# A change to a kernel

A Trainium2 kernel in Tile for eight cores. Each change is traced through the code before it is run; then its result is given, and at the end why.

## The inputs

From the reference program:

~~~python
D_MODEL = 1024
BATCH = 1
SEQ = 1024
DEPTH = 1
GRID_W = 64
CTX_LEN = 256
D_MIX = D_MODEL
D_SGU = D_MIX // 2
SGU_HEADS = 4
SGU_HEAD_DIM = D_SGU // SGU_HEADS
CHUNK = 128
D_LRU = D_MIX - D_SGU
LRU_HEADS = 8
LRU_HEAD_DIM = D_LRU // LRU_HEADS
CONV_W = 4
CONV_PAD = (1, 2)
RG_C = 8.0
N_EXPERTS = 16
EC_FACTOR = 2
D_EXPERT = 2048
N_MOD = 6
D_IN = 2 * D_SGU + 2 * D_LRU
EPS = 1e-6
kernel_name = "hybrid_sgu_rglru_ecmoe_dit"
_drawn_inputs = setup_float32
def setup_float32(seed: int = 0) -> dict:
    key = jax.random.key(0)
    ks = jax.random.split(key, 32)
    f32 = jnp.float32
    def nrm(k, shape, scale):
        return jax.random.normal(k, shape, f32) * scale
    a0 = jax.random.uniform(ks[20], (DEPTH, 2, D_LRU), f32, 0.9, 0.999)
    p = a0 ** (1.0 / RG_C)
    rg_lam = jnp.log(p) - jnp.log1p(-p)
    return {
        "x": nrm(ks[0], (BATCH, SEQ, D_MODEL), 1.0),
        "c": nrm(ks[1], (BATCH, D_MODEL), 1.0),
        "ctx": nrm(ks[2], (BATCH, CTX_LEN, D_MODEL), 1.0),
        "c_ctx": nrm(ks[3], (D_MODEL,), 1.0),
        "w_mod": nrm(ks[4], (DEPTH, D_MODEL, N_MOD * D_MODEL), 0.5 * D_MODEL ** -0.5),
        "b_mod": nrm(ks[5], (DEPTH, N_MOD * D_MODEL), 0.02),
        "norm1_g": 1.0 + nrm(ks[6], (DEPTH, D_MODEL), 0.02),
        "norm2_g": 1.0 + nrm(ks[7], (DEPTH, D_MODEL), 0.02),
        "w_in": nrm(ks[8], (DEPTH, D_MODEL, D_IN), D_MODEL ** -0.5),
        "sgu_g": 1.0 + nrm(ks[9], (DEPTH, D_SGU), 0.02),
        "sgu_w": nrm(ks[10], (DEPTH, SGU_HEADS, CHUNK, CHUNK), CHUNK ** -0.5),
        "sgu_b": 1.0 + nrm(ks[11], (DEPTH, SGU_HEADS, CHUNK), 0.02),
        "conv_w": nrm(ks[12], (DEPTH, CONV_W, D_LRU), CONV_W ** -0.5),
        "conv_b": nrm(ks[13], (DEPTH, D_LRU), 0.02),
        "rg_wa": nrm(ks[14], (DEPTH, 2, LRU_HEADS, LRU_HEAD_DIM, LRU_HEAD_DIM), LRU_HEAD_DIM ** -0.5),
        "rg_ba": nrm(ks[15], (DEPTH, 2, D_LRU), 0.02),
        "rg_wi": nrm(ks[16], (DEPTH, 2, LRU_HEADS, LRU_HEAD_DIM, LRU_HEAD_DIM), LRU_HEAD_DIM ** -0.5),
        "rg_bi": nrm(ks[17], (DEPTH, 2, D_LRU), 0.02),
        "rg_lam": rg_lam,
        "w_out": nrm(ks[18], (DEPTH, D_MIX, D_MODEL), D_MIX ** -0.5),
        "w_router": nrm(ks[19], (DEPTH, D_MODEL, N_EXPERTS), D_MODEL ** -0.5),
        "w1": nrm(ks[21], (DEPTH, N_EXPERTS, D_MODEL, D_EXPERT), D_MODEL ** -0.5),
        "w3": nrm(ks[22], (DEPTH, N_EXPERTS, D_MODEL, D_EXPERT), D_MODEL ** -0.5),
        "w2": nrm(ks[23], (DEPTH, N_EXPERTS, D_EXPERT, D_MODEL), D_EXPERT ** -0.5),
        "final_g": 1.0 + nrm(ks[24], (D_MODEL,), 0.02),
    }
def setup_float32(seed=0):
    import zlib
    import numpy as np
    out = dict(_drawn_inputs(seed))
    spreads = {}
    factors = {'norm1_g': 4.958,
     'norm2_g': 8.0,
     'sgu_g': 8.0,
     'sgu_b': 8.0,
     'rg_ba': 8.0,
     'rg_bi': 8.0,
     'final_g': 2.839}
    for name, (base, spread) in spreads.items():
        noise = np.random.default_rng([zlib.crc32(name.encode()), seed]).standard_normal(out[name].shape)
        drawn = base * np.exp(spread * noise) if base else spread * noise
        out[name] = __import__('jax').numpy.asarray(drawn.astype(out[name].dtype))
    for name, factor in factors.items():
        out[name] = (out[name] * factor).astype(out[name].dtype)
    return out
def setup_inputs():
    return {k: jnp.asarray(v).astype(jnp.bfloat16) for k, v in setup_float32(0).items()}
~~~

## The kernel

This version passes the check below.

~~~python
import ml_dtypes
import numpy as np
from concourse import bass, mybir
from concourse.replica_groups import get_cc_xor_peer_info
BF = mybir.dt.bfloat16
F32 = mybir.dt.float32
AF = mybir.ActivationFunctionType
ALU = mybir.AluOpType
AX = mybir.AxisListType
MESH = ("core_a", "core_b", "hbm")
RG = [list(range(8))]
EPS = 1e-6
NSLOT = 10
NLATE = 4
def input_shard_spec():
    return {
        "x": (None, MESH, None),
        "c": (None, MESH),
        "c_ctx": (MESH,),
        "w_mod": (None, MESH, None),
        "w1": (None, MESH, None, None),
        "w3": (None, MESH, None, None),
        "w2": (None, MESH, None, None),
    }
def _static_table():
    i = np.arange(128)
    ident = np.eye(128)
    iota = np.broadcast_to(i[None, :], (128, 128))
    later = -(i[None, :] <= i[:, None]).astype(np.float32)
    ones = np.ones((128, 128))
    return np.concatenate([ident, iota, later, ones], axis=1).astype(ml_dtypes.bfloat16)
def _core_table():
    t = np.zeros((8, 128, 68), np.float32)
    for r in range(8):
        t[r, :, 2 * r] = 1.0
        t[r, :, 16 + 2 * r + 1] = 1.0
        t[r, :, 32 + 7 + r] = 1.0
        t[r, :, 48 + 14 - r] = 1.0
        t[r, :, 64] = 0.0 if r == 0 else 1.0
        t[r, :, 65] = 0.0 if r == 7 else 1.0
    return t
def kernel(tc, ins, outs):
    nc = tc.nc
    out = outs[0]
    sync_dep = mybir.DependencyInfo(mybir.DependencyClass.Sync, mybir.DependencyReason.DATA)
    V, S, G, T = nc.vector, nc.scalar, nc.gpsimd, nc.tensor
    stat_d = nc.inline_tensor(_static_table(), name="stat_tab")
    core_d = nc.inline_tensor(_core_table(), name="core_tab")
    pid = nc.sync.partition_id()
    wpool_cm = tc.sbuf_pool(name="wts", bufs=1)
    wpool = wpool_cm.__enter__()
    cpool_cm = tc.sbuf_pool(name="keep", bufs=1)
    cp = cpool_cm.__enter__()
    ps_cm = tc.psum_pool(name="ps", bufs=6)
    pp = ps_cm.__enter__()
    def ps(shape=(128, 512), dt=F32):
        return pp.tile(list(shape), dt, name="ps", tag="ps", bufs=6)
    def acc(shape=(128, 512), dt=F32):
        return pp.tile(list(shape), dt, name="acc", tag="acc", bufs=2)
    def keep_warm(p, n, w=512):
        for _ in range(n):
            T.matmul(p[:, 0:w], lhsT=stat[:, 0:128], rhs=stat[:, 0:w], start=True, stop=True, skip_group_check=True)
    mix_cm = tc.sbuf_pool(name="mix", bufs=1)
    mp = mix_cm.__enter__()
    issued = []
    def wdma(o, i, q=nc.sync):
        d = q.dma_start(out=o, in_=i)
        if len(issued) >= 4:
            tc.add_manual_dep(d.ins, issued[-4].ins.name, sync_dep, reason="stream depth")
        issued.append(d)
    ms = tc.manual_schedule(engines={mybir.EngineType.PE, mybir.EngineType.Activation, mybir.EngineType.DVE, mybir.EngineType.Pool})
    ms.__enter__()
    t2 = dict(tag="t2", bufs=8)
    f5 = dict(tag="f5", bufs=6)
    hd = [slice(0, 4), slice(4, 8)]
    m1a = mp.tile([128, 8, 32], F32, name="m1a")
    m2a = mp.tile([128, 8, 32], F32, name="m2a")
    sall = mp.tile([128, 8, 32], F32, name="sall")
    h2a = cp.tile([128, 8, 1024], BF, name="h2a")
    ac = cp.tile([128, 8, 2], F32, name="ac")
    col = tc.collective(replica_groups=RG, shared_outs=[m1a[:], m2a[:], sall[:], h2a[:], ac[:]], sems=6)
    cc = col.__enter__()
    fg = cp.tile([128, 1024], BF, name="fg")
    eps_t = cp.tile([128, 2], F32, name="eps_t")
    V.memset(eps_t[:], EPS)
    half = cp.tile([128, 1], F32, name="half")
    V.memset(half[:], -0.5)
    ss = mp.tile([128, 2], F32, name="ss")
    V.memset(ss[:], 1.0)
    bd = mp.tile([128, 2, 8, 128], BF, name="bd")
    V.memset(bd[:], 0.0)
    AAH = mp.tile([128, 2, 8, 16], F32, name="AAH")
    Z = mp.tile([128, 8, 160], F32, name="Z")
    V.memset(Z[:], 0.0)
    Xp = mp.tile([128, 4, 169], BF, name="Xp")
    V.memset(Xp[:], 0.0)
    wm = mp.tile([128, 2048], BF, name="wm", tag="t4", bufs=1)
    warm = cp.tile([128, 2], F32, name="warm")
    S.activation(warm[:], eps_t[:], AF.Tanh)
    cc2 = mp.tile([128, 2], BF, name="cc2")
    nc.sync.dma_start(out=cc2[:, 0:1], in_=ins["c"].rearrange("o p -> p o"))
    nc.sync.dma_start(out=cc2[:, 1:2], in_=ins["c_ctx"].rearrange("(p o) -> p o", o=1))
    xt = mp.tile([128, 1024], BF, name="xt")
    nc.sync.dma_start(out=xt[:], in_=ins["x"][0])
    nc.sync.dma_start(out=wm[:], in_=ins["w_mod"][0, :, 0:2048])
    stat = cp.tile([128, 512], BF, name="stat")
    nc.gpsimd.dma_start(out=stat[:], in_=stat_d[:, :])
    vec = mp.tile([124, 128], BF, name="vec")
    row = 0
    rows = {}
    for nm, n in (("b_mod", 48), ("norm1_g", 8), ("rg_lam", 8), ("conv_w", 16), ("rg_ba", 8), ("rg_bi", 8),
                  ("conv_b", 4), ("norm2_g", 8), ("sgu_g", 4), ("final_g", 8), ("sgu_b", 4)):
        src = ins[nm][:] if len(ins[nm].shape) == 1 else ins[nm][0].flatten() if len(ins[nm].shape) > 2 else ins[nm][0]
        q = nc.gpsimd if row >= 80 else nc.scalar
        q.dma_start(out=vec[row:row + n, :], in_=src.rearrange("(n p) -> n p", p=128))
        rows[nm] = row
        row += n
    win = {}
    win_src = ins["w_in"][0].rearrange("(k p) f -> p k f", p=128)
    def load_win(c0):
        if c0 != 1024:
            win[c0] = wpool.tile([128, 8, 512], BF, name="wch", tag="wch", bufs=NSLOT)
        for k in range(4 if c0 == 1024 else 0, 8, 2):
            wdma(win[c0][:, k:k + 2, :], win_src[:, k:k + 2, c0:c0 + 512])
    win[1024] = wpool.tile([128, 8, 512], BF, name="wch", tag="wch", bufs=NSLOT)
    wdma(win[1024][:, 0:2, :], win_src[:, 0:2, 1024:1536])
    ct = mp.tile([35, 1024], BF, name="ct")
    ctx = ins["ctx"][0]
    nc.sync.dma_start(out=ct[1:33, :], in_=ctx[bass.ds(pid * 32, 32), :])
    nc.sync.dma_start(out=ct[0:1, :], in_=ctx[bass.ds((pid * 32 + 255) % 256, 1), :])
    nc.sync.dma_start(out=ct[33:35, :], in_=ctx[bass.ds((pid * 32 + 32) % 256, 2), :])
    ident = stat[:, 0:128]
    iota = stat[:, 128:256]
    later = stat[:, 256:384]
    onesb = stat[:, 384:512]
    wdma(win[1024][:, 2:4, :], win_src[:, 2:4, 1024:1536], nc.scalar)
    th = mp.tile([128, 2], F32, name="th")
    S.activation(th[:], cc2[:], AF.Tanh, scale=0.5)
    sil = mp.tile([128, 2], F32, name="sil")
    V.scalar_tensor_tensor(out=sil[:], in0=th[:], scalar=1.0, in1=cc2[:], op0=ALU.add, op1=ALU.mult)
    sil4 = mp.tile([128, 2, 2], BF, name="sil4")
    V.tensor_scalar(out=sil4[:, 0, :], in0=sil[:], scalar1=0.5, scalar2=None, op0=ALU.mult)
    V.scalar_tensor_tensor(out=sil4[:, 1, :], in0=sil[:], scalar=0.5, in1=sil4[:, 0, :], op0=ALU.mult, op1=ALU.subtract)
    junk = mp.tile([128, 1024], BF, name="junk", **t2)
    cn = mp.tile([35, 1024], BF, name="cn", **t2)
    xT = mp.tile([128, 8, 128], BF, name="xT", **t2)
    rs = mp.tile([128, 2], F32, name="rs")
    S.activation(junk[:], xt[:], AF.Square, accum_out=ss[:, 0:1])
    S.activation(warm[:, 0:1], eps_t[:, 0:1], AF.Softplus)
    V.tensor_scalar(out=ss[:, 0:1], in0=ss[:, 0:1], scalar1=1.0 / 1024, scalar2=EPS, op0=ALU.mult, op1=ALU.add)
    G.tensor_tensor(out=rs[:, 0:1], in0=ss[:, 0:1], in1=half[:], op=ALU.pow)
    S.activation(junk[0:35, :], ct[:], AF.Square, accum_out=ss[0:35, 1:2])
    load_win(1024)
    ctab = cp.tile([128, 68], F32, name="ctab")
    nc.sync.dma_start(out=ctab[:], in_=core_d[bass.ds(pid, 1), :, :].rearrange("o p f -> p (o f)"))
    m1ps = ps((128, 16, 2, 2))
    for b in range(16):
        T.matmul(m1ps[:, b], lhsT=wm[:, 128 * b:128 * b + 128], rhs=sil4[:].rearrange("p a b -> p (a b)"), start=True, stop=True)
    m1 = mp.tile([128, 16, 2], F32, name="m1")
    def bcast(dst, src, k):
        cc.remote_dma_broadcast_einops(dst, src, remote_sem=cc.sems[k], repeat="R p f -> S p R f")
        cc.wait_inc(cc.sems[k], 16, acquire=[dst])
    identf = cp.tile([128, 128], F32, name="identf")
    G.tensor_copy(identf[:], ident)
    dg = mp.tile([128, 2, 128], BF, name="dg")
    V.tensor_scalar(out=dg[:, 0, :], in0=ident, scalar1=rs[:, 0:1], scalar2=None, op0=ALU.mult)
    V.scalar_tensor_tensor(out=dg[:, 1, :], in0=ident, scalar=rs[:, 0:1], in1=dg[:, 0, :], op0=ALU.mult, op1=ALU.subtract)
    V.tensor_copy(m1[:], m1ps[:, :, 0, :])
    m1_done = V.tensor_tensor(out=m1[:], in0=m1[:], in1=m1ps[:, :, 1, :], op=ALU.add)
    bcast(m1a[:], m1[:].rearrange("p a b -> p (a b)"), 0)
    first = True
    for gi, nm in enumerate(("rg_wa", "rg_wi")):
        for par in range(2):
            src = ins[nm][0].rearrange("d (j two) i o -> two i (d j) o", two=2)[par]
            dd = nc.sync.dma_start(out=bd[64 * par:64 * par + 64, gi, :, 64 * par:64 * par + 64], in_=src)
            if first:
                tc.add_manual_dep(dd.ins, m1_done.ins.name, sync_dep, reason="exchange first")
            first = False
    wm2 = wpool.tile([128, 4096], BF, name="wch", tag="wch", bufs=NSLOT)
    for k in range(4):
        wdma(wm2[:, 1024 * k:1024 * k + 1024], ins["w_mod"][0, :, 2048 + 1024 * k:3072 + 1024 * k])
    load_win(512)
    sw = mp.tile([128, 4, 128], BF, name="sw")
    nc.sync.dma_start(out=sw[:], in_=ins["sgu_w"][0].rearrange("h p q -> p h q"))
    load_win(1536)
    load_win(0)
    wr = mp.tile([128, 8, 16], BF, name="wr")
    nc.sync.dma_start(out=wr[:], in_=ins["w_router"][0].rearrange("(k p) e -> p k e", p=128))
    wout = [wpool.tile([128, 4, 1024], BF, name="wch", tag="wch", bufs=NSLOT) for _ in range(2)]
    wout_src = ins["w_out"][0].rearrange("(k p) f -> p k f", p=128)
    for k in range(8):
        wdma(wout[k // 4][:, k % 4, :], wout_src[:, k, :])
    order = []
    for e in range(2):
        order += [(nm, e, g) for g in range(4) for nm in ("w1", "w3")] + [("w2", e, g) for g in range(4)]
    chunks = {}
    def load_chunk(key, pool, tag, bufs):
        nm, e, g = key
        src = ins[nm][0, e].rearrange("(k p) f -> p k f", p=128)
        if nm == "w2":
            t = pool.tile([128, 4, 1024], BF, name=tag, tag=tag, bufs=bufs)
            for k in range(4):
                wdma(t[:, k, :], src[:, 4 * g + k, :])
        else:
            t = pool.tile([128, 8, 512], BF, name=tag, tag=tag, bufs=bufs)
            for k in range(0, 8, 2):
                wdma(t[:, k:k + 2, :], src[:, k:k + 2, 512 * g:512 * g + 512])
        chunks[key] = t
    vps = ps((128, 124), BF)
    T.transpose(vps[:], vec[:], ident[0:124, 0:124])
    cv = cp.tile([128, 124], F32, name="cv")
    V.tensor_copy(cv[:], vps[:])
    def vcol(nm, i, n=1):
        return cv[:, rows[nm] + i:rows[nm] + i + n]
    pxs = [ps((128, n, 128)) for n in (4, 3, 1)]
    px = [pxs[0][:, b] for b in range(4)] + [pxs[1][:, b] for b in range(3)] + [pxs[2][:, 0]]
    pc = ps((128, 8, 36), BF)
    for b in range(8):
        for q in range(2):
            T.matmul(px[b], lhsT=xt[:, 128 * b:128 * b + 128], rhs=dg[:, q, :], start=q == 0, stop=q == 1)
    V.tensor_scalar(out=ss[:, 1:2], in0=ss[:, 1:2], scalar1=1.0 / 1024, scalar2=EPS, op0=ALU.mult, op1=ALU.add)
    G.tensor_tensor(out=rs[:, 1:2], in0=ss[:, 1:2], in1=half[:], op=ALU.pow)
    kk = mp.tile([128, 8], F32, name="kk")
    S.activation(kk[:], vcol("rg_lam", 0, 8), AF.Softplus, scale=-1.0)
    S.activation(warm[:, 0:1], kk[:, 0:1], AF.Tanh)
    cwd = mp.tile([128, 16, 128], BF, name="cwd", tag="c4", bufs=1)
    for i in range(8, 16):
        G.tensor_scalar(out=cwd[:, i, :], in0=ident, scalar1=vcol("conv_w", i), scalar2=None, op0=ALU.mult)
    V.tensor_scalar(out=cn[:], in0=ct[:], scalar1=rs[0:35, 1:2], scalar2=None, op0=ALU.mult)
    wp = ps()
    keep_warm(wp, 3)
    for b in range(8):
        T.transpose(pc[:, b, 0:35], cn[:, 128 * b:128 * b + 128], ident[0:35, 0:35])
    psb = ps((128, 4, 128))
    for h in range(4):
        T.transpose(psb[:, h], vcol("sgu_b", h).to_broadcast([128, 128]), identf[:])
    keep_warm(wp, 4)
    msum = mp.tile([128, 16, 2], F32, name="msum")
    V.tensor_reduce(out=msum[:].rearrange("p a b -> p (a b)"), in_=m1a[:].rearrange("p r c -> p c r"), axis=AX.X, op=ALU.add)
    V.tensor_tensor(out=msum[:], in0=msum[:], in1=vcol("b_mod", 0, 16).unsqueeze(2).to_broadcast([128, 16, 2]), op=ALU.add)
    g1s = mp.tile([128, 8, 2], F32, name="g1s")
    V.scalar_tensor_tensor(out=g1s[:], in0=msum[:, 8:16, :], scalar=1.0, in1=vcol("norm1_g", 0, 8).unsqueeze(2).to_broadcast([128, 8, 2]), op0=ALU.add, op1=ALU.mult)
    hT = mp.tile([128, 8, 163], BF, name="hT")
    hc = mp.tile([128, 8, 35], F32, name="hc", **t2)
    V.tensor_tensor(out=hc[:], in0=pc[:, :, 0:35], in1=g1s[:, :, 1:2].to_broadcast([128, 8, 35]), op=ALU.mult)
    V.tensor_tensor(out=hT[:, :, 128:163], in0=hc[:], in1=msum[:, 0:8, 1:2].to_broadcast([128, 8, 35]), op=ALU.add)
    V.tensor_scalar(out=hT[:, :, 128:129], in0=hT[:, :, 128:129], scalar1=ctab[:, 64:65], scalar2=None, op0=ALU.mult)
    V.tensor_scalar(out=hT[:, :, 161:163], in0=hT[:, :, 161:163], scalar1=ctab[:, 65:66], scalar2=None, op0=ALU.mult)
    for b in (0, 1, 2, 3, 7):
        S.activation(hT[:, b, 0:128], px[b], AF.Identity, bias=msum[:, b, 0:1], scale=g1s[:, b, 0:1])
    for b in (4, 5, 6):
        V.tensor_scalar(out=hT[:, b, 0:128], in0=px[b], scalar1=g1s[:, b, 0:1], scalar2=msum[:, b, 0:1], op0=ALU.mult, op1=ALU.add)
    sb_b = mp.tile([128, 512], BF, name="sb_b")
    S.copy(sb_b[:], psb[:].rearrange("p a b -> p (a b)"))
    def taps(js):
        for j in js:
            for i in (j, 4 + j):
                V.tensor_scalar(out=cwd[:, i, :], in0=ident, scalar1=vcol("conv_w", i), scalar2=None, op0=ALU.mult)
    taps([0])
    V.tensor_scalar(out=kk[:], in0=kk[:], scalar1=-4.0, scalar2=None, op0=ALU.mult)
    C = mp.tile([128, 4, 160], F32, name="C")
    Cb = mp.tile([128, 4, 160], BF, name="Cb")
    def proj(j):
        p = ps((128, 163))
        for k in range(8):
            T.matmul(p[:], lhsT=win[1024][:, k, 128 * j:128 * j + 128], rhs=hT[:, k, :], start=k == 0, stop=k == 7)
        xv = Xp[:, j, 0:134].rearrange("p (a b) -> p a b", a=2)[:, :, 1:65]
        if j % 2:
            S.copy(xv, p[:, 0:128].rearrange("p (a b) -> p a b", a=2))
            S.copy(Xp[:, j, 134:169], p[:, 128:163])
        else:
            V.tensor_copy(xv, p[:, 0:128].rearrange("p (a b) -> p a b", a=2))
            V.tensor_copy(Xp[:, j, 134:169], p[:, 128:163])
    def conv(j):
        p = ps((128, 168))
        for w in range(4):
            T.matmul(p[:, 0:166], lhsT=cwd[:, 4 * w + j, :], rhs=Xp[:, j, w:w + 166], start=w == 0, stop=w == 3)
        cx, pv = C[:, j, 0:128].rearrange("p (a b) -> p a b", a=2), p[:, 0:134].rearrange("p (a b) -> p a b", a=2)[:, :, 0:64]
        if j % 2:
            V.tensor_scalar(out=cx, in0=pv, scalar1=vcol("conv_b", j), scalar2=None, op0=ALU.add)
            V.tensor_scalar(out=C[:, j, 128:160], in0=p[:, 134:166], scalar1=vcol("conv_b", j), scalar2=None, op0=ALU.add)
        else:
            S.activation(cx, pv, AF.Identity, bias=vcol("conv_b", j))
            S.activation(C[:, j, 128:160], p[:, 134:166], AF.Identity, bias=vcol("conv_b", j))
        V.tensor_copy(Cb[:, j], C[:, j])
    proj(0)
    taps([1, 2, 3])
    proj(1)
    conv(0)
    proj(2)
    conv(1)
    proj(3)
    conv(2)
    conv(3)
    thr = mp.tile([128, 8, 160], F32, name="thr", **f5)
    thi = mp.tile([128, 8, 160], F32, name="thi", **f5)
    def gate_mm(gi, d, dst):
        for h in range(2):
            p = ps((128, 2, 160))
            for jj in range(2):
                j = 2 * h + jj
                dj = 4 * d + j
                b = rows["rg_ba"] + 8 * gi + dj
                T.matmul(p[:, jj], lhsT=vec[:], rhs=ident[0:124, b:b + 1].to_broadcast([124, 160]), start=jj == 0, stop=False, skip_group_check=True)
                T.matmul(p[:, jj], lhsT=bd[:, gi, dj, :], rhs=Cb[:, j, :], start=False, stop=True, skip_group_check=True)
            S.activation(dst[:, 4 * d + 2 * h:4 * d + 2 * h + 2], p[:], AF.Tanh, scale=0.5)
    Y = mp.tile([128, 8, 160], F32, name="Y", **f5)
    A = mp.tile([128, 8, 160], F32, name="A", **f5)
    tt = mp.tile([128, 8, 160], F32, name="tt", **f5)
    A2 = mp.tile([128, 8, 160], F32, name="A2", **f5)
    CH = mp.tile([128, 2, 8, 160], F32, name="CH")
    smry = mp.tile([128, 2, 2, 8], F32, name="smry")
    def fl(t, d):
        v = t[:, 4 * d:4 * d + 4, :].rearrange("p j t -> p (j t)")
        return v if d == 0 else v[:, ::-1]
    def step_y(d):
        V.scalar_tensor_tensor(out=Y[:, hd[d]], in0=thr[:, hd[d]], scalar=1.0, in1=kk[:, hd[d]].unsqueeze(2).to_broadcast([128, 4, 160]), op0=ALU.add, op1=ALU.mult)
    gate_mm(0, 0, thr)
    step_y(0)
    gate_mm(0, 1, thr)
    step_y(1)
    p2 = ps((128, 32, 2))
    for b in range(32):
        T.matmul(p2[:, b], lhsT=wm2[:, 128 * b:128 * b + 128], rhs=sil4[:, :, 0], start=True, stop=True)
    m2 = mp.tile([128, 32], F32, name="m2")
    V.tensor_copy(m2[:], p2[:, :, 0])
    V.tensor_tensor(out=m2[:], in0=m2[:], in1=p2[:, :, 1], op=ALU.add)
    bcast(m2a[:], m2[:], 2)
    def product(d):
        V.tensor_tensor_scan(out=fl(CH[:, 0], d), data0=fl(A, d), data1=fl(Z, d), initial=0.0, op0=ALU.mult, op1=ALU.add)
    for d in range(2):
        S.activation(A[:, hd[d]], Y[:, hd[d]], AF.Exp)
        S.activation(A2[:, hd[d]], Y[:, hd[d]], AF.Exp, scale=2.0)
        S.activation(tt[:, hd[d]], Y[:, hd[d]], AF.Tanh, scale=-1.0)
        cl = (slice(0, 129, 128), slice(127, 160, 32))[d]
        G.tensor_copy(Z[:, hd[d], cl], A[:, hd[d], cl])
        G.memset(A[:, hd[d], cl], 0.0)
    for d in range(2):
        product(d)
        V.scalar_tensor_tensor(out=A2[:, hd[d]], in0=A2[:, hd[d]], scalar=1.0, in1=tt[:, hd[d]], op0=ALU.add, op1=ALU.mult)
    for d in range(2):
        gate_mm(1, d, thi)
        V.scalar_tensor_tensor(out=thi[:, hd[d]], in0=thi[:, hd[d]], scalar=1.0, in1=C[:], op0=ALU.add, op1=ALU.mult)
    for d in range(2):
        S.activation(tt[:, hd[d]], A2[:, hd[d]], AF.Sqrt)
    vp = acc()
    for k in range(8):
        T.matmul(vp[:], lhsT=hT[:, k, 0:128], rhs=win[512][:, k, :], start=k == 0, stop=k == 7)
    gxp = acc((128, 4, 128))
    for j in range(4):
        for k in range(8):
            T.matmul(gxp[:, j], lhsT=win[1536][:, k, 128 * j:128 * j + 128], rhs=hT[:, k, 0:128], start=k == 0, stop=k == 7)
    gup = ps((128, 4, 128))
    for j in range(4):
        for k in range(8):
            T.matmul(gup[:, j], lhsT=win[0][:, k, 128 * j:128 * j + 128], rhs=hT[:, k, 0:128], start=k == 0, stop=k == 7)
    for d in range(2):
        V.scalar_tensor_tensor(out=thi[:, hd[d]], in0=thi[:, hd[d]], scalar=0.5, in1=tt[:, hd[d]], op0=ALU.mult, op1=ALU.mult)
        V.tensor_tensor_scan(out=fl(CH[:, 1], d), data0=fl(A, d), data1=fl(thi, d), initial=0.0, op0=ALU.mult, op1=ALU.add)
    md = cp.tile([128, 32], F32, name="md")
    wrg = mp.tile([128, 8, 16], F32, name="wrg")
    m2t = wrg[:].rearrange("p (a b) e -> p a (b e)", a=4)
    G.tensor_tensor(out=m2t, in0=m2a[:, 0:4], in1=m2a[:, 4:8], op=ALU.add)
    G.tensor_tensor(out=m2t[:, 0:2], in0=m2t[:, 0:2], in1=m2t[:, 2:4], op=ALU.add)
    G.tensor_tensor(out=m2t[:, 0], in0=m2t[:, 0], in1=m2t[:, 1], op=ALU.add)
    G.tensor_tensor(out=md[:], in0=m2t[:, 0], in1=vcol("b_mod", 16, 32), op=ALU.add)
    G2 = cp.tile([128, 8], F32, name="G2")
    G.tensor_tensor(out=G2[:], in0=md[:, 16:24], in1=vcol("norm2_g", 0, 8), op=ALU.mult)
    G.tensor_tensor(out=G2[:], in0=G2[:], in1=vcol("norm2_g", 0, 8), op=ALU.add)
    wrf = mp.tile([128, 8, 16], F32, name="wrf")
    G.tensor_copy(wrf[:], wr[:])
    G.tensor_tensor(out=wrg[:], in0=wrf[:], in1=G2[:].unsqueeze(2).to_broadcast([128, 8, 16]), op=ALU.mult)
    plc = ps((128, 16))
    for b in range(8):
        T.matmul(plc[:], lhsT=md[:, 8 + b:9 + b].to_broadcast([128, 128]), rhs=wrf[:, b], start=b == 0, stop=b == 7)
    lc = mp.tile([128, 16], F32, name="lc")
    pg = [ps((128, 4, 128)) for _ in range(2)]
    for hb in range(2):
        for b in range(4):
            T.transpose(pg[hb][:, b], md[:, 24 + 4 * hb + b:25 + 4 * hb + b].to_broadcast([128, 128]), identf[:])
    gv = mp.tile([128, 512], F32, name="gv", **t2)
    gv2 = mp.tile([128, 512], F32, name="gv2", **t2)
    gxT = mp.tile([128, 4, 128], F32, name="gxT", **t2)
    guT = mp.tile([128, 4, 128], F32, name="guT", **t2)
    vss = mp.tile([128, 4], F32, name="vss")
    vrs = mp.tile([128, 4], F32, name="vrs")
    mixT = mp.tile([128, 8, 128], BF, name="mixT")
    GC = mp.tile([128, 8, 128], F32, name="GC", tag="t4", bufs=1)
    swT = mp.tile([128, 4, 128], BF, name="swT")
    vn = mp.tile([128, 4, 128], BF, name="vn")
    sT = mp.tile([128, 4, 128], F32, name="sT", **t2)
    G0 = mp.tile([128, 4, 128], F32, name="G0", **t2)
    G0b = mp.tile([128, 4, 128], BF, name="G0b", **t2)
    g2r = cp.tile([128, 1024], F32, name="g2r")
    S.activation(gv[:], vp[:], AF.Gelu_apprx_tanh)
    S.activation(gxT[:], gxp[:], AF.Gelu_apprx_tanh)
    S.activation(guT[:], gup[:], AF.Gelu_apprx_tanh)
    for h in range(4):
        S.activation(gv2[:, 128 * h:128 * h + 128], gv[:, 128 * h:128 * h + 128], AF.Square, accum_out=vss[:, h:h + 1])
    G.tensor_tensor(out=GC[:, hd[0]], in0=CH[:, 0, hd[0], 0:128], in1=gxT[:], op=ALU.mult)
    G.tensor_scalar(out=vss[:], in0=vss[:], scalar1=1.0 / 128, scalar2=EPS, op0=ALU.mult, op1=ALU.add)
    G.tensor_tensor(out=vrs[:], in0=vss[:], in1=half[:].to_broadcast([128, 4]), op=ALU.pow)
    for d in range(2):
        for q, cl in enumerate(((159, 127), (128, 0))[d]):
            V.tensor_copy(smry[:, :, q, hd[d]], CH[:, :, hd[d], cl])
    bcast(sall[:], smry[:].rearrange("p a q b -> p (a q b)"), 1)
    G.tensor_tensor(out=GC[:, hd[1]], in0=CH[:, 0, hd[1], 0:128], in1=gxT[:], op=ALU.mult)
    S.copy(lc[:], plc[:])
    pw = ps((128, 4, 128), BF)
    for h in range(4):
        T.transpose(pw[:, h], sw[:, h], ident)
    S.copy(swT[:], pw[:])
    pxT = ps((128, 8, 128), BF)
    for b in range(8):
        T.transpose(pxT[:, b], xt[:, 128 * b:128 * b + 128], ident)
    for hb in range(2):
        S.copy(g2r[:, 512 * hb:512 * hb + 512], pg[hb][:].rearrange("p a b -> p (a b)"))
    S.copy(xT[:], pxT[:])
    S.activation(warm[:, 1:2], xT[:, 0, 0:1], AF.Exp, scale=0.0)
    V.tensor_tensor(out=G0[:], in0=CH[:, 1, 0:4, 0:128], in1=CH[:, 1, 4:8, 0:128], op=ALU.add)
    V.tensor_tensor(out=G0b[:], in0=G0[:], in1=gxT[:], op=ALU.mult)
    V.tensor_tensor(out=vn[:], in0=gv[:].rearrange("p (h c) -> p h c", h=4), in1=vrs[:].unsqueeze(2).to_broadcast([128, 4, 128]), op=ALU.mult)
    keep_warm(ps(), 4)
    yps = [acc((128, 4, 128)) for _ in range(2)]
    def out_proj(w, k, rhs, first=False, last=False):
        for b in range(8):
            T.matmul(yps[b // 4][:, b % 4], lhsT=w[:, k, 128 * b:128 * b + 128], rhs=rhs, start=first and b % 4 == 0, stop=last, skip_group_check=True)
    out_proj(wout[1], 0, G0b[:, 0], first=True)
    sp_ = ps((128, 4, 128))
    for h in range(4):
        T.matmul(sp_[:, h], lhsT=vn[:, h], rhs=swT[:, h], start=True, stop=True)
    for k in range(1, 4):
        out_proj(wout[1], k, G0b[:, k])
    for h in range(4):
        V.scalar_tensor_tensor(out=sT[:, h], in0=sp_[:, h], scalar=vcol("sgu_g", h), in1=sb_b[:, 128 * h:128 * h + 128], op0=ALU.mult, op1=ALU.add)
        if h % 2:
            G.tensor_tensor(out=mixT[:, h - 1:h + 1], in0=sT[:, h - 1:h + 1], in1=guT[:, h - 1:h + 1], op=ALU.mult)
    for k in range(4):
        out_proj(wout[0], k, mixT[:, k])
    sv = sall[:].rearrange("p r (h q dj) -> p r h q dj", h=2, q=2)
    for ah in range(2):
        for d in range(2):
            src = sv[:, :, ah, :, 4 * d:4 * d + 4]
            if d:
                src = src[:, ::-1]
            V.tensor_copy(AAH[:, ah, 4 * d:4 * d + 4, :].rearrange("p j (q r) -> p j q r", q=2), src.rearrange("p r q j -> p j q r"))
        if ah == 0:
            V.memset(AAH[:, 0, :, 0:1], 0.0)
    stt_ = mp.tile([128, 8, 16], F32, name="stt_")
    V.tensor_tensor_scan(out=stt_[:].rearrange("p a b -> p (a b)"), data0=AAH[:, 0].rearrange("p a b -> p (a b)"), data1=AAH[:, 1].rearrange("p a b -> p (a b)"), initial=0.0, op0=ALU.mult, op1=ALU.add)
    V.tensor_tensor(out=stt_[:].rearrange("p (d j) s -> p d j s", d=2), in0=stt_[:].rearrange("p (d j) s -> p d j s", d=2), in1=ctab[:, 32:64].rearrange("p (d s) -> p d s", d=2).unsqueeze(2).to_broadcast([128, 2, 4, 16]), op=ALU.mult)
    carry = mp.tile([128, 8], F32, name="carry")
    V.tensor_reduce(out=carry[:], in_=stt_[:], axis=AX.X, op=ALU.add)
    lt = mp.tile([128, 4, 128], F32, name="lt", tag="c4", bufs=1)
    for j in range(4):
        S.activation(lt[:, j], GC[:, j], AF.Copy, scale=carry[:, j:j + 1])
        V.scalar_tensor_tensor(out=mixT[:, 4 + j], in0=GC[:, 4 + j], scalar=carry[:, 4 + j:5 + j], in1=lt[:, j], op0=ALU.mult, op1=ALU.add)
    x1T = mp.tile([128, 8, 128], F32, name="x1T", **f5)
    sq = mp.tile([128, 8, 128], BF, name="sq", **t2)
    for k in range(4):
        out_proj(wout[1], k, mixT[:, 4 + k], last=k == 3)
    sp2 = ps((128, 1))
    lg = ps((128, 16))
    for b in (4, 5):
        S.activation(x1T[:, b], yps[1][:, b - 4], AF.Copy, scale=md[:, b:b + 1])
        G.tensor_tensor(out=x1T[:, b], in0=x1T[:, b], in1=xT[:, b], op=ALU.add)
    border = (0, 1, 2, 3, 6, 7, 4, 5)
    for b in (0, 1, 2, 3, 6, 7):
        V.scalar_tensor_tensor(out=x1T[:, b], in0=yps[b // 4][:, b % 4], scalar=md[:, b:b + 1], in1=xT[:, b], op0=ALU.mult, op1=ALU.add)
    for b in border:
        if b > 5:
            V.tensor_tensor(out=sq[:, b], in0=x1T[:, b], in1=x1T[:, b], op=ALU.mult)
        else:
            S.activation(sq[:, b], x1T[:, b], AF.Square)
        T.matmul(lg[:], lhsT=x1T[:, b], rhs=wrg[:, b], start=b == 0, stop=b == 5)
    for b in range(8):
        T.matmul(sp2[:], lhsT=sq[:, b], rhs=onesb[:, 0:1], start=b == 0, stop=b == 7)
    s2 = mp.tile([128, 1], F32, name="s2")
    V.tensor_scalar(out=s2[:], in0=sp2[:], scalar1=1.0 / 1024, scalar2=EPS, op0=ALU.mult, op1=ALU.add)
    r2 = mp.tile([128, 1], F32, name="r2")
    G.tensor_tensor(out=r2[:], in0=s2[:], in1=half[:], op=ALU.pow)
    lgs = mp.tile([128, 16], F32, name="lgs")
    V.scalar_tensor_tensor(out=lgs[:], in0=lg[:], scalar=r2[:], in1=lc[:], op0=ALU.mult, op1=ALU.add)
    mx = mp.tile([128, 1], F32, name="mx")
    V.tensor_reduce(out=mx[:], in_=lgs[:], axis=AX.X, op=ALU.max, negate=True)
    ex = mp.tile([128, 16], F32, name="ex")
    sm = mp.tile([128, 1], F32, name="sm")
    S.activation(ex[:], lgs[:], AF.Exp, bias=mx[:], accum_out=sm[:])
    V.reciprocal(sm[:], sm[:])
    aff = mp.tile([128, 8, 2], F32, name="aff")
    V.tensor_scalar(out=aff[:].rearrange("p r e -> p (r e)"), in0=ex[:], scalar1=sm[:], scalar2=None, op0=ALU.mult)
    cc.remote_dma_broadcast_einops(ac[:], aff[:], remote_sem=cc.sems[3], rearrange="R p S f -> S p R f")
    cc.wait_inc(cc.sems[3], 16, acquire=[ac[:]])
    h2 = mp.tile([128, 2, 512], BF, name="h2", **t2)
    x1 = cp.tile([128, 2, 512], F32, name="x1")
    pr = [ps((128, 4, 128)) for _ in range(2)]
    for hb in range(2):
        for b in range(4):
            T.transpose(pr[hb][:, b], x1T[:, 4 * hb + b], identf[:])
        S.activation(h2[:, hb], pr[hb][:].rearrange("p a b -> p (a b)"), AF.Copy, scale=r2[:])
        bcast(h2a[:, :, 512 * hb:512 * hb + 512], h2[:, hb], 4 + hb)
    col.__exit__(None, None, None)
    for hb in range(2):
        V.tensor_copy(x1[:, hb], pr[hb][:].rearrange("p a b -> p (a b)"))
    for key in order[:NSLOT]:
        load_chunk(key, wpool, "wch", NSLOT)
    mix_cm.__exit__(None, None, None)
    late_cm = tc.sbuf_pool(name="late", bufs=1, reuse_waits="tile")
    lp = late_cm.__enter__()
    for key in order[NSLOT:NSLOT + NLATE]:
        load_chunk(key, lp, "wl", NLATE)
    for key in order[NSLOT + NLATE:20]:
        load_chunk(key, wpool, "wch", NSLOT)
    recv = [wpool.tile([128, 8, 512], BF, name="wch", tag="wch", bufs=NSLOT) for _ in range(2)]
    for key in order[20:]:
        load_chunk(key, lp, "wl", NLATE)
    P = lp.tile([128, 2, 8, 128], BF, name="P")
    PT = lp.tile([128, 2, 8, 128], BF, name="PT")
    hid = {e: lp.tile([128, 16, 128], BF, name=f"hid{e}") for e in range(2)}
    xe = {e: lp.tile([128, 8, 128], BF, name=f"xe{e}") for e in range(2)}
    ye = {e: lp.tile([128, 1024], BF, name=f"ye{e}") for e in range(2)}
    achl = lp.tile([128, 8, 2, 2], BF, name="achl")
    V.tensor_copy(achl[:, :, :, 0], ac[:])
    V.tensor_tensor(out=achl[:, :, :, 1], in0=ac[:], in1=achl[:, :, :, 0], op=ALU.subtract)
    rowb = lp.tile([128, 2, 1024], F32, name="rowb", tag="rb", bufs=1)
    pe_rows = {}
    def rows_of(e):
        pe_rows[e] = [ps((128, 4, 128)) for _ in range(2)]
        for hb in (1, 0):
            for b in range(4):
                T.transpose(pe_rows[e][hb][:, b], ac[:, 4 * hb + b, e:e + 1].to_broadcast([128, 128]), identf[:])
    def rows_out(e):
        for hb in (1, 0):
            o = rowb[:, e, 512 * hb:512 * hb + 512]
            p = pe_rows[e][hb][:].rearrange("p a b -> p (a b)")
            if hb and e == 0:
                V.tensor_copy(o, p)
            else:
                S.copy(o, p)
    rank = lp.tile([128, 8, 2], F32, name="rank")
    rankx = lp.tile([128, 8, 2], F32, name="rankx")
    jk = lp.tile([128, 1024], BF, name="jk")
    gate = lp.tile([128, 2], F32, name="gate")
    rp = {}
    cmps = {}
    jv = lp.tile([128, 128], BF, name="jv")
    behind = lp.tile([128, 2, 8], F32, name="behind")
    V.memset(behind[:], 0.0)
    def compare(e, ks):
        for k in ks:
            a = ac[:, k, e:e + 1]
            cmp_ = lp.tile([128, 1024], BF, name="cmp", tag="cmp", bufs=5)
            m = 128 * k + 128
            tie = lp.tile([128, 128], BF, name="tie", tag="tie", bufs=6)
            V.tensor_scalar(out=cmp_[:, m - 128:1024], in0=rowb[:, e, m - 128:1024], scalar1=a, scalar2=None, op0=ALU.is_le)
            if k < 3:
                G.tensor_scalar(out=tie[:], in0=rowb[:, e, m - 128:m], scalar1=a, scalar2=None, op0=ALU.is_equal)
                G.tensor_tensor(out=tie[:], in0=tie[:], in1=later, op=ALU.mult)
            else:
                V.scalar_tensor_tensor(out=tie[:], in0=rowb[:, e, m - 128:m], scalar=a, in1=later, op0=ALU.is_equal, op1=ALU.mult)
            if k < 6:
                S.activation(jk[:, m:1024], cmp_[:, m:1024], AF.Copy, scale=-1.0, bias=1.0, accum_out=behind[:, e, k:k + 1])
            elif k < 7:
                V.tensor_scalar(out=jv[:], in0=rowb[:, e, m:1024], scalar1=a, scalar2=None, op0=ALU.is_gt, op1=ALU.add, accum_out=behind[:, e, k:k + 1])
            cmps[e, k] = cmp_, tie
    def count(e, ks):
        if e not in rp:
            rp[e] = acc((128, 8))
        for k in ks:
            cmp_, tie = cmps[e, k]
            for i in range(k, 8):
                T.matmul(rp[e][:, i:i + 1], lhsT=cmp_[:, 128 * i:128 * i + 128], rhs=onesb[:, 0:1], start=k == 4 and i == 4, stop=False, skip_group_check=True)
            T.matmul(rp[e][:, k:k + 1], lhsT=tie[:], rhs=onesb[:, 0:1], start=False, stop=k == 7, skip_group_check=True)
    ahead = lp.tile([128, 8], F32, name="ahead")
    ties = lp.tile([128, 8], F32, name="ties")
    def rank_rows(e, ks):
        for k in ks:
            a = ac[:, k, e:e + 1]
            cmp_ = lp.tile([128, 1024], BF, name="cmp", tag="cmp", bufs=5)
            m = 128 * k
            if k:
                V.tensor_scalar(out=cmp_[:, 0:m], in0=rowb[:, e, 0:m], scalar1=a, scalar2=None, op0=ALU.is_ge)
            V.tensor_scalar(out=cmp_[:, m:1024], in0=rowb[:, e, m:1024], scalar1=a, scalar2=None, op0=ALU.is_gt)
            S.activation(jk[:], cmp_[:], AF.Copy, accum_out=ahead[:, k:k + 1])
            tie = lp.tile([128, 128], BF, name="tie", tag="tie", bufs=6)
            V.scalar_tensor_tensor(out=tie[:], in0=rowb[:, e, m:m + 128], scalar=a, in1=later, op0=ALU.is_equal, op1=ALU.mult, accum_out=ties[:, k:k + 1])
    def select(e):
        if e == 0:
            V.tensor_tensor(out=rank[:, :, e], in0=rp[e][:], in1=behind[:, e], op=ALU.add)
        else:
            V.scalar_tensor_tensor(out=rank[:, :, e], in0=ahead[:], scalar=-1.0, in1=ties[:], op0=ALU.add, op1=ALU.subtract)
        for i in range(8):
            V.tensor_scalar(out=P[:, e, i], in0=iota, scalar1=rank[:, i, e:e + 1], scalar2=None, op0=ALU.is_equal)
    def gather(e):
        p = gp[e]
        for ds, is_ in ((range(4), range(4)), (range(4), range(4, 8)), (range(4, 8), range(8))):
            for d in ds:
                pd = p[d % 4][:, d // 4]
                for i in is_:
                    T.matmul(pd, lhsT=h2a[:, i, 128 * d:128 * d + 128], rhs=P[:, e, i], start=i == 0 and d < 4, stop=i == 7, skip_group_check=True)
                if 7 not in is_:
                    continue
                if d % 2:
                    V.tensor_scalar(out=xe[e][:, d], in0=pd, scalar1=G2[:, d:d + 1], scalar2=md[:, 8 + d:9 + d], op0=ALU.mult, op1=ALU.add)
                else:
                    S.activation(xe[e][:, d], pd, AF.Identity, scale=G2[:, d:d + 1], bias=md[:, 8 + d:9 + d])
    def gates(e):
        p = ps((128, 2))
        for i in range(8):
            T.matmul(p[:], lhsT=P[:, e, i], rhs=achl[:, i, e], start=i == 0, stop=i == 7)
        V.tensor_reduce(out=gate[:, e:e + 1], in_=p[:], axis=AX.X, op=ALU.add)
    def select_rows(e):
        for r in range(8):
            V.tensor_scalar(out=P[:, e, r], in0=iota, scalar1=rankx[:, r, e:e + 1], scalar2=None, op0=ALU.is_equal)
    def turn_rows(e):
        p = ps((128, 8, 128), BF)
        for r in range(8):
            T.transpose(p[:, r], P[:, e, r], ident)
        S.copy(PT[:, e], p[:])
    def ffn13(e, g):
        p1 = ps((128, 4, 128))
        p3 = ps((128, 4, 128))
        for pt, nm in ((p1, "w1"), (p3, "w3")):
            w = chunks[nm, e, g]
            for f in range(4):
                for k in range(8):
                    T.matmul(pt[:, f], lhsT=w[:, k, 128 * f:128 * f + 128], rhs=xe[e][:, k], start=k == 0, stop=k == 7)
        sg = lp.tile([128, 4, 128], F32, name="sg", tag="sg", bufs=2)
        S.activation(sg[:], p1[:], AF.Silu)
        V.tensor_tensor(out=hid[e][:, 4 * g:4 * g + 4], in0=sg[:], in1=p3[:], op=ALU.mult)
    def ffn2(e, cols):
        yp = [ps((128, c1 - c0)) for c0, c1 in cols]
        for g in range(4):
            w = chunks["w2", e, g]
            for t, (c0, c1) in zip(yp, cols):
                for k in range(4):
                    T.matmul(t[:], lhsT=hid[e][:, 4 * g + k], rhs=w[:, k, c0:c1], start=g == 0 and k == 0, stop=g == 3 and k == 3)
        for t, (c0, c1) in zip(yp, cols):
            V.scalar_tensor_tensor(out=ye[e][:, c0:c1], in0=t[:], scalar=gate[:, e:e + 1], in1=g2r[:, c0:c1], op0=ALU.mult, op1=ALU.mult)
    def send(e, c0, c1, dst, sem):
        c2.remote_dma_broadcast_einops(dst, ye[e][:, c0:c1], remote_sem=c2.sems[sem], repeat="R p f -> S p R f")
        c2.wait_inc(c2.sems[sem], 16, acquire=[dst])
    def place(e, src, c0, c1, start=False, stop=False):
        t = tot[c0 // 512][:, c0 % 512:c0 % 512 + c1 - c0]
        for r in range(8):
            T.matmul(t, lhsT=PT[:, e, r], rhs=src[:, r], start=start and r == 0, stop=stop and r == 7, skip_group_check=True)
    for hb in range(2):
        p = ps((128, 4, 128))
        for b in range(4):
            T.transpose(p[:, b], vcol("final_g", 4 * hb + b).to_broadcast([128, 128]), identf[:])
        S.copy(fg[:, 512 * hb:512 * hb + 512], p[:].rearrange("p a b -> p (a b)"))
    keep_warm(ps(), 4)
    rows_of(0)
    rows_out(0)
    rows_of(1)
    gp = {0: [ps((128, 2, 128)) for _ in range(4)]}
    for k in (4, 0, 1, 2, 3, 5, 6, 7):
        compare(0, [k])
        count(0, [k])
        keep_warm(gp[0][3][:].rearrange("p a b -> p (a b)"), 2, 256)
    select(0)
    rows_out(1)
    gather(0)
    rank_rows(1, [0, 1, 2])
    ffn13(0, 0)
    gates(0)
    rank_rows(1, [3, 4, 5])
    ffn13(0, 1)
    rank_rows(1, [6, 7])
    ffn13(0, 2)
    select(1)
    ffn13(0, 3)
    gp[1] = [ps((128, 2, 128)) for _ in range(4)]
    gather(1)
    gates(1)
    ffn2(0, [(0, 512), (512, 1024)])
    ob = lp.tile([128, 2, 512], BF, name="ob")
    xah = lp.tile([128, 2, 512], BF, name="xah")
    xal = lp.tile([128, 2, 512], BF, name="xal")
    xg = lp.tile([128, 1024], F32, name="xg")
    fin = lp.tile([128, 8, 512], BF, name="fin", tag="rb", bufs=1)
    G.memset(fin[:], 0.0)
    rows_in = [recv[0], fin]
    pieces = [(0, 512), (512, 768), (768, 1024)]
    with tc.collective(replica_groups=RG, shared_outs=[rankx[:], recv[0][:], recv[1][:], fin[:], h2a[:]], sems=15) as c2:
        c2.remote_dma_broadcast_einops(rankx[:], rank[:], remote_sem=c2.sems[14], rearrange="R p S f -> S p R f")
        c2.wait_inc(c2.sems[14], 16, acquire=[rankx[:]])
        send(0, 0, 512, recv[0][:], 0)
        ffn13(1, 0)
        for hb in range(2):
            S.copy(xah[:, hb], x1[:, hb])
            V.tensor_tensor(out=xal[:, hb], in0=x1[:, hb], in1=xah[:, hb], op=ALU.subtract)
        select_rows(0)
        select_rows(1)
        ffn13(1, 1)
        turn_rows(0)
        turn_rows(1)
        tot = [acc() for _ in range(2)]
        ffn13(1, 2)
        place(0, recv[0][:], 0, 512, start=True)
        hold = lp.tile([128, 1], F32, name="hold")
        hh = G.memset(hold[:], 0.0)
        tc.add_manual_dep(hh.ins, issued[-4].ins.name, sync_dep, reason="weights first")
        send(0, 512, 1024, recv[1][:], 1)
        ffn13(1, 3)
        ffn2(1, pieces)
        for q, (c0, c1) in enumerate(pieces):
            send(1, c0, c1, h2a[:, :, c0:c1], 2 + q)
        fs = lp.tile([128, 4], F32, name="fs")
        V.memset(fs[:, 3:4], EPS)
        f1 = lp.tile([128, 1], F32, name="f1")
        for hb in range(2):
            T.matmul(tot[hb][:], lhsT=ident, rhs=xah[:, hb], start=hb == 1, stop=False, skip_group_check=True)
            T.matmul(tot[hb][:], lhsT=ident, rhs=xal[:, hb], start=False, stop=False, skip_group_check=True)
        place(0, recv[1][:], 512, 1024)
        for q, (c0, c1) in enumerate(pieces):
            place(1, h2a[:, :, c0:c1], c0, c1, stop=True)
            t = tot[c0 // 512][:, c0 % 512:c0 % 512 + c1 - c0]
            S.activation(jk[:, c0:c1], t, AF.Square, scale=1.0 / 32, accum_out=fs[:, q:q + 1])
            if q == 2:
                V.tensor_reduce(out=f1[:], in_=fs[:], axis=AX.X, op=ALU.add)
            V.tensor_tensor(out=xg[:, c0:c1], in0=t, in1=fg[:, c0:c1], op=ALU.mult)
        f2 = lp.tile([128, 1], F32, name="f2")
        G.tensor_tensor(out=f2[:], in0=f1[:], in1=half[:], op=ALU.pow)
        obf = ob[:].rearrange("p a b -> p (a b)")
        for hb in range(2):
            V.tensor_scalar(out=ob[:, hb, 0:288], in0=xg[:, 512 * hb:512 * hb + 288], scalar1=f2[:], scalar2=None, op0=ALU.mult)
            S.activation(ob[:, hb, 288:512], xg[:, 512 * hb + 288:512 * hb + 512], AF.Copy, scale=f2[:])
        ov = out[0].rearrange("(r p) d -> p r d", p=128)
        nc.sync.dma_start(out=ov[:, 0, :], in_=obf)
        for arm in tc.SwitchCoreId([mybir.EngineType.Pool], n=128):
            r = arm.logical % 8
            peers = [get_cc_xor_peer_info(arm.logical - r + q, q, node_id_4=arm.node_id_4) for q in range(8)]
            for hb in range(2 if r else 0):
                c2.remote_dma(rows_in[hb][:, r], ob[:, hb], remote_sem=c2.sems[6 + 4 * hb + r // 2], pid=peers[r].peer_pid, routing_id=peers[r].peer_routing_id, dma_engine_mask=peers[r].peer_dma_mask)
            if r == 0:
                for hb in range(2):
                    for q in range(4):
                        n = sum(peers[z].peer_dma_mask.bit_count() for z in (2 * q, 2 * q + 1) if z)
                        c2.wait_inc(c2.sems[6 + 4 * hb + q], n, acquire=[rows_in[hb][:, max(1, 2 * q):2 * q + 2]])
    ms.__exit__(None, None, None)
    for hb in range(2):
        for q in range(4):
            (nc.sync if q % 2 else nc.scalar).dma_start(out=ov[:, max(1, 2 * q):2 * q + 2, 512 * hb:512 * hb + 512], in_=rows_in[hb][:, max(1, 2 * q):2 * q + 2])
    late_cm.__exit__(None, None, None)
    ps_cm.__exit__(None, None, None)
    cpool_cm.__exit__(None, None, None)
    wpool_cm.__exit__(None, None, None)
~~~

## The check

Each version is built for the chip and then run in the instruction-level simulator with its race detector on. The run must end, and the outputs must be finite and agree with the reference within bounds. A version can fail by a data race, a semaphore race, a deadlock, NaN or inf, wrong values, a read of memory that it has not written, or a refusal by the build. The simulator fills memory that was never written with NaN and refuses most reads of bytes that still belong to an earlier tile. Tile gives a tile its slot at its first write; tiles of one tag take their slots in the order in which the code first writes them, while other ready work may be reordered; a deadlock over slots is found when the kernel is built.

## Change 1, to the kernel above

~~~diff
--- before.py
+++ after.py
@@ -511,7 +511,7 @@
         load_chunk(key, lp, "wl", NLATE)
     for key in order[NSLOT + NLATE:20]:
         load_chunk(key, wpool, "wch", NSLOT)
-    recv = [wpool.tile([128, 8, 512], BF, name="wch", tag="wch", bufs=NSLOT) for _ in range(2)]
+    recv = [wpool.tile([128, 8, 512], BF, name="wch", tag="wch", bufs=NSLOT) for _ in range(3)]
     for key in order[20:]:
         load_chunk(key, lp, "wl", NLATE)
     P = lp.tile([128, 2, 8, 128], BF, name="P")
@@ -632,8 +632,8 @@
         yp = [ps((128, c1 - c0)) for c0, c1 in cols]
         for g in range(4):
             w = chunks["w2", e, g]
-            for t, (c0, c1) in zip(yp, cols):
-                for k in range(4):
+            for k in range(4):
+                for t, (c0, c1) in zip(yp, cols):
                     T.matmul(t[:], lhsT=hid[e][:, 4 * g + k], rhs=w[:, k, c0:c1], start=g == 0 and k == 0, stop=g == 3 and k == 3)
         for t, (c0, c1) in zip(yp, cols):
             V.scalar_tensor_tensor(out=ye[e][:, c0:c1], in0=t[:], scalar=gate[:, e:e + 1], in1=g2r[:, c0:c1], op0=ALU.mult, op1=ALU.mult)
@@ -680,9 +680,10 @@
     xg = lp.tile([128, 1024], F32, name="xg")
     fin = lp.tile([128, 8, 512], BF, name="fin", tag="rb", bufs=1)
     G.memset(fin[:], 0.0)
-    rows_in = [recv[0], fin]
+    V.memset(recv[2][:], 0.0)
+    rows_in = [recv[2], fin]
     pieces = [(0, 512), (512, 768), (768, 1024)]
-    with tc.collective(replica_groups=RG, shared_outs=[rankx[:], recv[0][:], recv[1][:], fin[:], h2a[:]], sems=15) as c2:
+    with tc.collective(replica_groups=RG, shared_outs=[rankx[:], recv[0][:], recv[1][:], recv[2][:], fin[:], h2a[:]], sems=15) as c2:
         c2.remote_dma_broadcast_einops(rankx[:], rank[:], remote_sem=c2.sems[14], rearrange="R p S f -> S p R f")
         c2.wait_inc(c2.sems[14], 16, acquire=[rankx[:]])
         send(0, 0, 512, recv[0][:], 0)
@@ -697,7 +698,6 @@
         turn_rows(1)
         tot = [acc() for _ in range(2)]
         ffn13(1, 2)
-        place(0, recv[0][:], 0, 512, start=True)
         hold = lp.tile([128, 1], F32, name="hold")
         hh = G.memset(hold[:], 0.0)
         tc.add_manual_dep(hh.ins, issued[-4].ins.name, sync_dep, reason="weights first")
@@ -710,8 +710,9 @@
         V.memset(fs[:, 3:4], EPS)
         f1 = lp.tile([128, 1], F32, name="f1")
         for hb in range(2):
-            T.matmul(tot[hb][:], lhsT=ident, rhs=xah[:, hb], start=hb == 1, stop=False, skip_group_check=True)
+            T.matmul(tot[hb][:], lhsT=ident, rhs=xah[:, hb], start=True, stop=False, skip_group_check=True)
             T.matmul(tot[hb][:], lhsT=ident, rhs=xal[:, hb], start=False, stop=False, skip_group_check=True)
+        place(0, recv[0][:], 0, 512)
         place(0, recv[1][:], 512, 1024)
         for q, (c0, c1) in enumerate(pieces):
             place(1, h2a[:, :, c0:c1], c0, c1, stop=True)
~~~

### Trace

1. The hunks in order.
 - `recv` grows from two to three tiles of tag `wch` (10 slots, `[128, 8, 512]` BF).
 - `ffn2` swaps its `k` and `t` loops; it touches `hid`, `w2` chunks and tag `ps`.
 - `V.memset(recv[2][:], 0.0)` is added and `rows_in` becomes `[recv[2], fin]`.
 - `shared_outs` of `c2` gains `recv[2][:]`.
 - `place(0, recv[0][:], 0, 512, start=True)` leaves its position after `ffn13(1, 2)`.
 - The identity matmul takes `start=True` for both halves, and `place(0, recv[0][:], 0, 512)` follows it without a start.

2. Can the third tile deadlock over `wch` slots? First writes in order: win 1024, wm2, win 512, win 1536, win 0, two wout (7 tiles); then order[0:10] (tiles 8 to 17); then order[14:20] (18 to 23); then the recv tiles (24 to 26).
 - Tiles 18 to 23 need six releases after tile 17: order[0] to order[5], the w1/w3 chunks of expert 0 for g = 0, 1, 2, last read in `ffn13(0, 2)`.
 - Three more releases come from order[6] and order[7], read in `ffn13(0, 3)`, and order[8] or order[9], the `w2` chunks g = 0, 1 read in `ffn2(0, ...)`.
 - The new first write is the memset, which stands after `ffn2(0, [(0, 512), (512, 1024)])`. recv[0] and recv[1] are first written by the collective after it, so recv[2] takes a slot before them, against the list order. All three slots become free by the end of `ffn2(0)`.

3. Does anything `ffn2(0)` needs sit behind the memset? On the Vector queue its predecessors are the evictions `V.scalar_tensor_tensor(out=ye[e]...)` of that same `ffn2(0)`, plus the gate reduce and `gather(1)`. On PE, `ffn2(0)` needs `hid[0]` and the four w2 chunks; g = 2, 3 are order[10] and order[11] in `lp`, loaded before tiles 18 to 23. The later loads order[20:] take `wl` slots freed by `ffn2(0)` and `ffn13(1, 0)`; neither recv nor the memset feeds `ffn13(1, 0)`'s weights. No cycle forms. The pool keeps its 10 slots, so space does not grow.

4. The swapped loop. For cols `[(0, 512), (512, 1024)]`, the first trips are g=0, k=0, t=0 with start, then g=0, k=0, t=1 with start, then k=1 for both without. A middle trip, g=2, k=1, adds to both. The last, g=3, k=3, carries stop for each.
 - Two groups are open at once. Could one start clear the other's bits? The Trainium skill's page on PSUM says the clear covers the 2 KiB bank holding the output. Each `ps(...)` tile is padded to one bank, so t=0 and t=1 lie in different banks.
 - `ffn2(1, pieces)` has widths 512, 256, 256 in three tiles, hence three banks, out of six slots of tag `ps`. Each receives 16 matmuls, the first with start. Operand slices are unchanged: `w[:, k, c0:c1]` with `hid[e][:, 4 * g + k]`. The sums are the same.

5. The accumulators. `tot` is two `acc()` tiles, one bank each. Previously tot[0] was opened by `place(..., start=True)`. Now the loop gives hb=0: xah with start, xal without; hb=1: the same.
 - The start matmul writes all 512 columns and 128 partitions, setting every bit of the bank.
 - `place(0, recv[0][:], 0, 512)` has start False, so its eight matmuls add to tot[0], and recv[1] adds to tot[1]. Pieces then run: (0, 512) into tot[0], (512, 768) and (768, 1024) into columns 0:256 and 256:512 of tot[1].
 - Does any start remain after a partial sum? `start and r == 0` is False in all five place calls. No partial sum is lost and no term is dropped or doubled.
 - xah and xal for both halves are written after `ffn13(1, 0)`, well before this read. The acc slots are first written tot[0], then tot[1], in code order; earlier holders, ending with `rp[0]`, are last read in `select(0)`.

6. Is recv[0] safe with its read moved later? Its writers are the broadcast of `send(0, 0, 512, recv[0][:], 0)` only, waited on by `c2.wait_inc(c2.sems[0], 16, acquire=[dst])`. In the old form, the final row transfers also wrote recv[0], so the early read mattered: the later broadcasts came after it. With the read after those broadcasts, a peer that has finished could write while core 0 still reads. The row transfers now target `rows_in[hb][:, r]` with `rows_in[0] = recv[2]`, so no second writer of recv[0] exists. That suspicion closes on the `rows_in` line.

7. recv[2]'s own accesses. Local write: the Vector memset of all eight rows, bf16 in SBUF, legal. Remote writes: rows 1 to 7 on core 0, columns of half 0, by `c2.remote_dma`. Local reads: the output DMAs after `ms.__exit__`, rows `max(1, 2 * q):2 * q + 2`.
 - Could a peer's write land before core 0's memset? recv[2] is named in `shared_outs`, as fin is, and the memset precedes entry to the collective. Independently, a peer's `ob` depends on its piece sums, which need core 0's expert-1 broadcasts; those need core 0's `ffn2(1)` evictions on the Vector queue after the memset, and the Trainium skill's DVE and PSUM pages describe that queue as strict FIFO.
 - On cores other than 0 nothing arrives, and rows 1 to 7 are zeros rather than unwritten bytes. The result row on those cores is still `ov[:, 0]`.
 - On core 0 each quarter is acquired by `c2.wait_inc(c2.sems[6 + 4 * hb + q], n, acquire=[rows_in[hb][:, max(1, 2 * q):2 * q + 2]])`, which now names recv[2]. Semaphores 6 to 13 and their counts are untouched.

8. Could a peer broadcast land in the slot of recv[0] or recv[1] while a slower core still reads weights there? The third slot is freed only by `ffn2(0)`, later than the two used before. Entry to the collective with these tiles in `shared_outs` must await their slots, and each core's slot freeing needs only its own PE work and weight loads, so entry cannot be circular. How the builder realises that entry is not printed; the same entry already has to cover h2a, read by `gather(1)` just before.

9. Removing the earlier place also removes PE's early wait on sems[0]. `hold` depends on `issued[-4]`, and `send(0, 512, 1024, ...)` on `ye[0]`; neither used that place. `ffn13(1, 3)` and `ffn2(1)` do not read recv[0], so nothing relied on that wait.

10. Weighing: no step left a fault. The riskiest new access is the peers' row writes into recv[2] against its memset and its slot's former weights; `shared_outs=[..., recv[2][:], fin[:], h2a[:]]`, with the memset ahead of it, closes it. The PSUM restart closes through `start=True` on both identity matmuls. The forecast is a pass, the remaining doubt lying in slot handling at collective entry.

Verdict before the run: it passes the check (chance of passing: 88 in 100).

### Result

The version passed the check.

## Why change 1 passed

A near version read memory that it had not written, or went out of bounds:

~~~text
concourse.bass_interp.WorkerFailure: Worker process crashed during simulation: 2 (exit code 1), 3 (exit code 1), 4 (exit code 1), 5 (exit code 1), 6 (exit code 1), 7 (exit code 1), 8 (exit code 1)
Worker 2 raised RuntimeError: Attempt to read data for sbuf tensor wch_1007 (id: 120) accessed memory that's potentially conflicting with
- wch_941 (line 201, id: 106)
(The other workers' errors are in this exception's `raised`, and on stderr.)
~~~

From that version to this one:

~~~diff
--- before.py
+++ after.py
@@ -681,4 +681,5 @@
     fin = lp.tile([128, 8, 512], BF, name="fin", tag="rb", bufs=1)
     G.memset(fin[:], 0.0)
+    V.memset(recv[2][:], 0.0)
     rows_in = [recv[2], fin]
     pieces = [(0, 512), (512, 768), (768, 1024)]
~~~

The weak point is `rows_in = [recv[2], fin]`. After `ms.__exit__` every core runs the output DMAs that read `rows_in[hb][:, max(1, 2 * q):2 * q + 2]`, rows 1 to 7. The row transfers run under `range(2 if r else 0)` and only the r == 0 arm announces their counts; `peers[r]` takes them to core 0. On the seven other cores nothing is ever delivered into recv[2], which no `send` targets either. The announced count does not stop the read there: a wait declared in one arm is padded up in the other arms at the join, so the output DMAs go ahead without any data having come.

`V.memset(recv[2][:], 0.0)` is the only write of those rows there. It also takes the `wch` slot over from the earlier weight tile. The near version differs only in lacking it: workers 2 to 8 crashed, and worker 2's message names a read of `wch_1007` conflicting with `wch_941`. The added line writes only recv[2] and removes the fault, so `wch_1007` is recv[2]; `wch_941` is an earlier tile of the same tag. Worker 1 is not listed, which fits core 0, where peers fill rows 1 to 7.

In the kernel before the change, recv[0] held this place and `send(0, 0, 512, recv[0][:], 0)` had filled all its rows on every core; `fin` had `G.memset(fin[:], 0.0)`.

The deciding rule, that the simulator refuses most reads of bytes still belonging to an earlier tile, comes from the statement of the check, and the message shows such a refusal.

The accumulation also holds: `start=True` on the first xah matmul opens each `tot` bank, and every `place` after it adds.

The trace in hindsight. The forecast was right. Step 7 decided it: it saw that on cores other than 0 nothing arrives and that the memset leaves "zeros rather than unwritten bytes", exactly what the near version lacked. Step 10 ranked the peers' writes against the memset as riskiest, whereas the near run shows the local output read to be the place that breaks.

The counts recompute: tiles 1 to 26 of tag `wch`, 16 matmuls per `ffn2` tile, five `place` trips without a start. Step 8 rested on collective entry that is not printed. The pass settles in the simulator the open doubts over the early slot of recv[2] and over that entry; order on a chip was not run.

To carry over. When a receive buffer is replaced by a fresh tile, check on each core, not only on the one that receives, who writes every row that a later unconditional DMA reads.
